# A change to a kernel

A Trainium2 kernel in Tile. Each change is traced through the code before it is run; then its result is given, and at the end why.

## The inputs

From the reference program:

~~~python
D_MODEL = 1024
BATCH = 1
SEQ = 256
DEPTH = 1
N_META = 16
D_MIX = 2 * D_MODEL
SSD_HEAD_DIM = 64
SSD_HEADS = 24
D_SSD = SSD_HEADS * SSD_HEAD_DIM
SSD_GROUPS = 4
SSD_STATE = 128
SSD_CONV = 4
SSD_CHUNK = 128
D_XBC = D_SSD + 2 * SSD_GROUPS * SSD_STATE
D_SC = D_MIX - D_SSD
SC_CONV = 3
D_IN = D_SSD + D_XBC + SSD_HEADS + 3 * D_SC
PEER_HEADS = 8
PEER_KEYS = 128
PEER_EXPERTS = PEER_KEYS * PEER_KEYS
PEER_TOPK = 16
PEER_QDIM = 256
PEER_HALF = PEER_QDIM // 2
PEER_BLOCK = 512
EPS = 1e-6
DEPTH_2 = 2
N_A_LAYERS = DEPTH_2 // 2
N_B_LAYERS = DEPTH_2 - N_A_LAYERS
HG_EXPAND = 128
HG_HEADS = D_MODEL // HG_EXPAND
HG_DV = D_MODEL // HG_HEADS
HG_CHUNK = 32
ATT_HEAD_DIM = 64
ATT_Q_HEADS = D_MODEL // ATT_HEAD_DIM
ATT_KV_HEADS = 2
ATT_GROUP = ATT_Q_HEADS // ATT_KV_HEADS
WINDOW = 128
D_FF = 2816
CONV_WIDTH = 3
F32 = jnp.float32
_drawn_inputs = setup_inputs
def setup_inputs(seed=0):
    out = dict(first_inputs(seed))
    for name, value in second_inputs(seed + 1).items():
        if name != "x":
            out[name + "_2"] = value
    return out
def setup_inputs(seed=0):
    import zlib
    import numpy as np
    out = dict(_drawn_inputs(seed))
    spreads = {}
    factors = {'hg_norm_2': 3.036,
     'hg_lb_logits_2': 7.027,
     'hg_out_norm_2': 5.064,
     'kv_norm_2': 8.0,
     'attn_norm_2': 8.0,
     'attn_sinks_2': 83.793,
     'ffn_norm_2': 2.838,
     'ffn_conv_b_2': 4.368,
     'final_norm_2': 22.842}
    for name, (base, spread) in spreads.items():
        noise = np.random.default_rng([zlib.crc32(name.encode()), seed]).standard_normal(out[name].shape)
        drawn = base * np.exp(spread * noise) if base else spread * noise
        out[name] = __import__('jax').numpy.asarray(drawn.astype(out[name].dtype))
    for name, factor in factors.items():
        out[name] = (out[name] * factor).astype(out[name].dtype)
    return out
~~~

## The kernel

This version passes the check below. Parts that the changes do not touch are left out, as marked.

~~~python
import numpy as np
from contextlib import ExitStack
import concourse.bass as bass
import concourse.tile as tile
from concourse import mybir
import concourse._compat as _compat
def _quiet(msg, *args, **kwargs):
    pass
_compat.warn_once_per_call_stack = _quiet
_compat.log.warn_once_per_call_stack = _quiet
try:
    bass.log.warn_once_per_call_stack = _quiet
except Exception:
    pass
F = mybir.dt.float32
FR = mybir.dt.float32r
U32 = mybir.dt.uint32
I32 = mybir.dt.int32
AF = mybir.ActivationFunctionType
OP = mybir.AluOpType
AX = mybir.AxisListType
EPS = 1e-6
BIG = 1e30
NFF = 22
T0 = 16
_C = {}
def _consts():
    cols, off = [], 0
    def put(name, arr):
        nonlocal off
        arr = np.asarray(arr, np.float32).reshape(128, -1)
        _C[name] = (off, arr.shape[1])
        cols.append(arr)
        off += arr.shape[1]
# ... lines 35 to 40 stand in the diff
    second = off
    lev = [np.eye(128)]
    for l in range(7):
        s = 1 << l
        same = (i[:, None] // (2 * s)) == (i[None, :] // (2 * s))
        lev.append(same & ((i[:, None] // s) % 2 == 0) & ((i[None, :] // s) % 2 == 1))
    put("lev", np.stack(lev, 1))
    d0 = i[:, None] - i[None, :]
    put("dist0", np.where(d0 >= 0, d0, BIG))
    k = np.arange(256)
    d1 = i[:, None] + 128 - k[None, :]
    put("dist1", np.where((d1 >= 0) & (d1 < 128), d1, BIG))
    return np.ascontiguousarray(np.concatenate(cols, 1)), first, second
# ... lines 54 to 67 left out
def layout(inp):
# ... lines 69 to 80 left out
    for what in MIX:
        if what == "d":
            ch.append(A(wdt, 0))
# ... lines 84 to 107 left out
    for base in (2048, 3072):
        for n in range(2):
            for q in range(4):
                ch.append(Bc(w, base + n * 512, q))
# ... lines 112 to 114 left out
    for l in range(2):
        w = g["ffn_w_up_2"][l]
        ch = []
        for i in range(NFF):
            ch.append(A(w, i * 128))
            ch.append(A(w, 2816 + i * 128))
# ... lines 121 to 130 left out
    def cols(x):
        return x.reshape(-1, 128).T
    pv = np.zeros((128, _po), np.float32)
    def put(n, arr):
        c0, wd = _P[n]
        pv[:, c0:c0 + wd] = arr.reshape(128, wd)
    put("ssd_norm", cols(g["ssd_norm_w"][0]))
    put("hg_out_norm", cols(g["hg_out_norm_2"][0]))
# ... lines 139 to 141 left out
    put("conv_w", reord(g["conv_ssd_w"][0]))
    put("conv_b", reord(g["conv_ssd_b"][0][None]))
    put("sc_w", g["conv_sc_w"][0].reshape(3, 4, 128).transpose(2, 1, 0))
    for l in range(2):
        put(f"fw{l}", g["ffn_conv_w_2"][l].reshape(3, NFF, 128).transpose(2, 1, 0))
        put(f"fb{l}", cols(g["ffn_conv_b_2"][l]))
    put("lb", g["hg_lb_logits_2"].reshape(2, 8, 128).transpose(2, 0, 1))
# ... lines 149 to 160 left out
def build(tc, a, out):
    nc = tc.nc
    top = ExitStack()
    with top:
        const = top.enter_context(tc.tile_pool(name="const", bufs=1))
        wsp = top.enter_context(tc.tile_pool(name="wsp", bufs=3))
        ps = top.enter_context(tc.tile_pool(name="ps", bufs=2, space=bass.MemoryType.PSUM))
        dram = top.enter_context(tc.tile_pool(name="dram", bufs=1, space=bass.MemoryType.DRAM))
        small = top.enter_context(tc.tile_pool(name="small", bufs=2))
        AREA = 146.25
        NB = int(AREA * 1024)
        areap = top.enter_context(tc.tile_pool(name="areap", bufs=1, reuse_waits="tile"))
        ring = areap.ring(NB, name="area")
# ... lines 174 to 177 left out
        def place(off, shape, dtype, name):
# ... lines 179 to 186 left out
            return ring.tile([128] + list(shape[1:]), dtype, name=name)
        class Pool:
            def __init__(self, lo, hi, bufs=1):
                self.off, self.hi, self.bufs, self.tags = int(lo * 1024), int(hi * 1024), bufs, {}
            def tile(self, shape, dtype, name=None, tag=None, bufs=None):
                bufs = bufs or self.bufs
                t = self.tags.get(tag or name)
                if t is None:
                    n = 4
                    for d in shape[1:]:
                        n *= d
                    n = (n + 31) // 32 * 32
                    t = self.tags[tag or name] = [[], 0, shape, dtype]
                    for _ in range(bufs):
                        t[0].append(place(self.off, shape, dtype, name))
                        self.off += n
                    assert self.off <= self.hi, (name, self.off, self.hi)
                slots, i, sh, dt_ = t
                assert sh[1:] == shape[1:] and dt_ == dtype, name
                t[1] = i + 1
                x = slots[i % len(slots)]
                return x[:shape[0]] if shape[0] < 128 else x
        V, S, PE, SP = nc.vector, nc.scalar, nc.tensor, nc.sync
# ... lines 210 to 213 left out
        def tt(o, x, y, op):
            V.tensor_tensor(out=o, in0=x, in1=y, op=op)
        def ts(o, x, s1, s2, op0, op1=None):
            if op1 is None:
                V.tensor_scalar(o, x, s1, None, op0=op0)
            else:
                V.tensor_scalar(o, x, s1, s2, op0=op0, op1=op1)
        def stt(o, x, s, y, op0, op1):
            V.scalar_tensor_tensor(o, x, s, y, op0=op0, op1=op1)
        def act(o, i, f, **kw):
            S.activation(o, i, f, **kw)
        def bcast_rows(ap, off, n):
            return bass.AP(tensor=ap.tensor, offset=ap.offset + off, ap=[[0, 128], [1, n]])
        def load_gain(pool, name):
            t = pool.tile([128, 1024], F, name="gain_" + name, bufs=1)
            SP.dma_start(t, bcast_rows(a["gains"], GAINS.index(name) * 1024, 1024))
            return t
        hr = Pool(56, 64)
        hres = hr.tile([128, 2, 1024], F, name="hres")
        xpp = Pool(0, 32, 2)
# ... lines 234 to 237 left out
        V.memset(ones, 1.0)
        warm = small.tile([128, 1], F, name="warm")
        act(warm, ones[:, :1], AF.Square)
        SP.dma_start(hres[:, 0], a["x"][:128])
        SP.dma_start(grow, a["gains"][:1])
        SP.dma_start(cst[:, :128], a["cst"][:, :128])
        SP.dma_start(hres[:, 1], a["x"][128:])
        SP.dma_start(metat, a["meta"])
        pv = const.tile([128, _po], F, name="pv")
        rows = const.tile([128, 88], F, name="rows")
        def C(n):
            o_, w_ = _C[n]
            return cst[:, o_:o_ + w_] if o_ < _CST1 else cst2[:, o_ - _CST2:o_ - _CST2 + w_]
# ... lines 251 to 256 left out
        ident, iota = C("ident"), C("iota")
# ... lines 258 to 268 left out
        raws, hs, ls, spare = {}, {}, {}, {}
        def pump_dma():
            while st["dma"] < min(len(srcs), st["split"] + RAW):
                t = wsp.tile([128, 1024], F, name="raw", tag="raw", bufs=RAW)
                SP.dma_start(t, srcs[st["dma"]])
                raws[st["dma"]] = t
                st["dma"] += 1
        def pump_split():
# ... lines 277 to 279 left out
            if i in spare:
                h, l = (spare[i].tile([128, 1024], FR, name=f"{n}{i}") for n in ("wh", "wl"))
# ... lines 282 to 284 left out
            r = raws.pop(i)
# ... lines 286 to 290 left out
        def pump():
            while st["split"] < min(len(srcs), st["n"] + SA + 1):
# ... lines 293 to 296 left out
        def take():
            n = st["n"]
            st["n"] += 1
            return hs.pop(n), ls.pop(n)
        posts, sides = [], []
        def post(lag, fn):
            posts.append((st["done"] + lag, fn))
        def run_posts(force=False):
            while True:
# ... lines 306 to 308 left out
                for p in due:
                    posts.remove(p)
                    p[1]()
        def add_side(gen, rate=1.0):
            sides.append([gen, rate, 0.0])
        def step_sides():
            for s in list(sides):
                s[2] += s[1]
                while s[2] > 0.0:
                    try:
                        c = next(s[0])
                    except StopIteration:
                        sides.remove(s)
# ... lines 322 to 327 left out
        def drain():
            run_posts(True)
            while sides:
                step_sides()
                run_posts(True)
        def wait(cond):
            while not cond():
# ... lines 335 to 345 left out
        def mm_b(o, hl, xh, xl, k0, sl, first, last, nk=2):
            h, l = (x.rearrange("p (k c) -> p k c", k=nk) for x in hl)
            for j in range(nk):
                mm(o, xh[:, k0 + j, sl], h[:, j], first and j == 0, False)
                mm(o, xh[:, k0 + j, sl], l[:, j], False, False)
                mm(o, xl[:, k0 + j, sl], h[:, j], False, last and j == nk - 1)
        def wb(outs, xh, xl, k0, c0, first, last):
            hl = wnext()
            for t in range(2):
                mm_b(outs[t], hl, xh, xl, k0, slice(c0 + t * 128, c0 + t * 128 + 128), first, last)
            tick()
        def rstd_of(ssq, n, width, np_=128, eps=EPS):
            h = small.tile([128, 8], F, name="rv", bufs=4)[:np_, :n]
            i = small.tile([128, 8], I32, name="rr", bufs=4)[:np_, :n]
            t = small.tile([128, 8], F, name="rt", bufs=4)[:np_, :n]
            r = i.bitcast(F)
            ts(h, ssq, -0.5 / width, -0.5 * eps, OP.mult, OP.add)
            ts(i, h.bitcast(I32), -0.5, float(0x5F3759DF - (1 << 30) - (1 << 22)), OP.mult, OP.add)
            for _ in range(3):
                if n <= 2:
                    for c in range(n):
                        c = slice(c, c + 1)
                        stt(t[:, c], r[:, c], h[:, c], r[:, c], OP.mult, OP.mult)
                        stt(r[:, c], t[:, c], 1.5, r[:, c], OP.add, OP.mult)
                else:
                    tt(t, r, r, OP.mult)
                    tt(t, t, h, OP.mult)
                    stt(r, t, 1.5, r, OP.add, OP.mult)
# ... lines 374 to 391 left out
        def start_next(h, l, c0, nh, between):
            outs = [bank("acc") for _ in range(nh)]
            hls = [take() for _ in range(nh)]
# ... lines 395 to 402 left out
        def scale_of(s2, r):
            rb = rbp.tile([128, 256], F, name="rb")
            if s2 is not None:
                V.tensor_copy(r, rstd_of(s2, 2, 1024))
            p = bank("sm")
            for b in range(2):
                dg = rbp.tile([128, 128], F, name="dg")
                ts(dg, ident, r[:, b:b + 1], None, OP.mult)
# ... lines 411 to 413 left out
        def out_phase(pool, xh, xl, c0, ks, res, sets, nh, rs=None):
# ... lines 415 to 417 left out
            def A(b, n, p):
                cc = slice(n * 512, n * 512 + 512)
                if rs is None:
                    tt(res[:, b, cc], res[:, b, cc], p, OP.add)
                else:
                    stt(res[:, b, cc], p, rs[:, b:b + 1], res[:, b, cc], OP.mult, OP.add)
# ... lines 424 to 431 left out
            pp0 = [bank("acc") for _ in range(2)]
            pp1 = [bank("acc") for _ in range(2)]
# ... lines 434 to 439 left out
            hls = [take() for _ in range(3)]
            def pe(b):
                for i, hl in enumerate(hls):
                    mm_b(pp1[b], hl, xh, xl, 2 * ks[nq - 3 + i], slice(c0 + b * 128, c0 + b * 128 + 128),
# ... lines 444 to 460 left out
            tt(s2, ssb[:, 0], ssb[:, 1], OP.add)
            return outs, s2
        def last_phase(pool, xh, xl, ks, res, rs, gain):
            ssb = small.tile([128, 2, 2], F, name="ssb")
            nq = len(ks)
            def A(b, n, p):
                cc = slice(n * 512, n * 512 + 512)
                stt(res[:, b, cc], p, rs[:, b:b + 1], res[:, b, cc], OP.mult, OP.add)
                sq = pool.tile([128, 512], F, name="sqs", bufs=1)
                act(sq, res[:, b, cc], AF.Square, accum_out=ssb[:, b, n:n + 1])
            pp0 = [bank("acc") for _ in range(2)]
# ... lines 472 to 481 left out
            pp1 = [bank("acc") for _ in range(2)]
# ... lines 483 to 486 left out
            hls = [take() for _ in range(3)]
            for b in range(2):
                for i, hl in enumerate(hls):
                    mm_b(pp1[b], hl, xh, xl, 2 * ks[nq - 3 + i], slice(b * 128, b * 128 + 128), False, i == 2)
                A(b, 1, pp1[b])
                s1 = small.tile([128, 1], F, name="ss1")
                tt(s1, ssb[:, b, 0:1], ssb[:, b, 1:2], OP.add)
                r = rstd_of(s1, 1, 1024)
                act(zg[b], zg[b], AF.Copy, scale=r)
                stt(zg[b, 1], res[:, b, 512:], r, gain[:, 512:], OP.mult, OP.mult)
                for n in range(2):
                    SP.dma_start(out[b * 128:(b + 1) * 128, n * 512:n * 512 + 512], zg[b, 1] if n else zg[b])
        pump_dma()
        SP.dma_start(cst[:, 128:], a["cst"][:, 128:_CST1])
        SP.dma_start(pv, a["pv"])
        SP.dma_start(rows, bcast_rows(a["rows"], 0, 88))
        m1 = Pool(64, AREA)
        cstm = m1.tile([128, _CST2 - _CST1], F, name="cstm")
        SP.dma_start(cstm, a["cst"][:, _CST1:_CST2])
        tri, ugt = (cstm[:, _C[n][0] - _CST1:_C[n][0] - _CST1 + 128] for n in ("tri", "ugt"))
        gmix = [bank("acc") for _ in range(2)]
# ... lines 508 to 511 left out
        V.memset(ss3, 1.0)
        def first_half(x, r, n, c0, np_=128):
            z = xpp.tile([128, 512], F, name="xz", bufs=6)
            stt(z[:np_], x[:np_, n * 512:n * 512 + 512], r, gmix[n][:np_], OP.mult, OP.mult)
# ... lines 516 to 526 left out
        ppz = [bank("acc") for _ in range(2)]
        hls = [take() for _ in range(3)]
        for t in range(2):
            for i in range(3):
                mm_b(ppz[t], hls[i], xTh, xTl, 2 * i, slice(T0 + t * 128, T0 + t * 128 + 128), i == 0, False)
# ... lines 532 to 534 left out
        mx_ = Pool(0, 32)
        m2 = Pool(32, 56, 2)
# ... lines 537 to 552 left out
        V.memset(btok[:, 0], 0.0)
        V.memset(xw[:, 0], 0.0)
        def dt_side(dtr):
# ... lines 556 to 567 left out
            tt(u, pdt3, R("dt_bias")[:, None, :].to_broadcast([128, 3, 24]), OP.add)
            ts(q, u, -1.0, None, OP.mult)
# ... lines 570 to 572 left out
            ts(q, e, 2.0, None, OP.add)
            V.reciprocal(zz.rearrange("p c h -> p (c h)"), q.rearrange("p c h -> p (c h)"))
            tt(zz, zz, e, OP.mult)
            tt(z2, zz, zz, OP.mult)
            ts(q, z2, 2.0 / 19, 2.0 / 17, OP.mult, OP.add)
            yield
            for n in (15, 13, 11, 9, 7, 5, 3, 1):
                tt(q, q, z2, OP.mult)
                ts(q, q, 2.0 / n, None, OP.add)
# ... lines 582 to 584 left out
            V.memset(dt[:, 0], 0.0)
            stt(dt[:, 1:3], u[:, 1:3], 0.0, q[:, 1:3], OP.max, OP.add)
            stt(dt[:16, 0], u[:16, 0], 0.0, q[:16, 0], OP.max, OP.add)
            stt(aa, dt, -1.0, ea[:, None, :].to_broadcast([128, 3, 24]), OP.mult, OP.mult)
            yield
            pd = bank("sm")
            for c in range(2):
                mm(pd[:, c * 24:c * 24 + 24], tri, aa[:, c + 1], True, True)
                mm(pd[:, 48 + c * 24:72 + c * 24], ugt, aa[:, c], True, True)
            mm(pd[:, 96:120], ones, aa[:, 1], True, True)
            yield
            act(ecs.rearrange("p c h -> p (c h)"), pd[:, :48], AF.Exp)
            act(eds.rearrange("p c h -> p (c h)"), pd[:, 48:96], AF.Exp)
# ... lines 598 to 603 stand in the diff
            bc = lambda t, n=128: t[:n, :, None].to_broadcast([n, 6, 64])
            iB, iC, iX = g, 4 + g, 8 + 3 * g
            yield from wait(lambda: flag["dt"] and flag["x"] >= 5 * g + 4)
            pA = bank("tr")
            PE.transpose(pA[:16, :128], xbc[:, iB, :16], ident)
            PE.transpose(pA[:, 128:256], xbc[:, iB, B0], ident)
            pB = bank("tr")
            for j in range(3):
                PE.transpose(pB[:16, j * 128:(j + 1) * 128], xbc[:, iX + j, :16], ident)
            pC = bank("sm")
            mm(pC[:, :128], xbc[:, iB, B0], xbc[:, iC, B0], True, True)
# ... lines 615 to 619 left out
            tt(cbm[:, :, g], pC[:, :256].rearrange("p (c t) -> p c t", c=2),
               tri[:, None, :].to_broadcast([128, 2, 128]), OP.mult)
            def segm(c):
                r = []
                for hf in range(2):
                    m_ = m2.tile([128, 3, 128], F, name="segm", bufs=4)
# ... lines 626 to 628 left out
                    r.append(m_)
# ... lines 630 to 639 left out
            def segs(ms, tag):
                r = []
                for hf in range(2):
# ... lines 643 to 645 left out
                    r.append(p)
                return r
            pl = segs(ms0, "sm")
            ms1 = segm(1)
            yield
            pl += segs(ms1, "tr")
# ... lines 652 to 655 left out
            for p in pl:
                x = m2.tile([128, 3, 128], F, name="lt", bufs=4)
                act(x, p[:, :384].rearrange("p (h t) -> p h t", h=3), AF.Exp)
                lt.append(x)
            yield
            for i in range(4):
                tt(lt[i], lt[i], cbm[:, i // 2, g][:, None, :].to_broadcast([128, 3, 128]), OP.mult)
# ... lines 663 to 666 left out
            pr0 = m2.tile([128, 384], F, name="pr0", bufs=1)
            pr1 = m2.tile([128, 384], F, name="pr1", bufs=1)
            act(pr0, pS0[:, :384], AF.Copy)
            tt(hv(pr1), hv(pS0[:, :384]), bc(etot[:, hh]), OP.mult)
            tt(pr1, pr1, pS1[:, :384], OP.add)
# ... lines 672 to 684 left out
            for c, py, po in ((0, py0, po0), (1, py1, po1)):
                yt = m2.tile([128, 384], F, name="yt")
                tt(hv(yt), hv(po[:, :384]), bc(ecs[:, c, hh]), OP.mult)
                tt(yt, yt, yy[:, c, cc], OP.add)
                tt(yy[:, c, cc], yt, py[:, :384], OP.add)
                yield
            yield from wait(lambda: flag["z"] >= (384 * g + 383) // 512)
            ssg = small.tile([128, 2], F, name="ssg")
            for c in range(2):
                tt(yy[:, c, cc], yy[:, c, cc], zsil[:, c, cc], OP.mult)
                yt = m2.tile([128, 384], F, name="yt")
# ... lines 696 to 708 left out
            for j in range(3):
# ... lines 710 to 713 left out
                stt(mixl[:, k], p, gn, mixh[:, k].bitcast(F), OP.mult, OP.subtract)
# ... lines 715 to 718 left out
        def xbc_chunk(g, j):
            c = (g, 4 + g, 8 + 3 * g, 9 + 3 * g, 10 + 3 * g)[j]
            pp = bank("acc")[:, :272]
            wa(pp, xTh, xTl, 0, 272)
            def fn():
                t = xbc[:, c]
                act(t, pp, AF.Identity, scale=cw[:, c, 3:4], bias=cb[:, c:c + 1])
                for s in (1, 2, 3):
                    stt(t[:, s:], pp[:, :272 - s], cw[:, c, 3 - s:4 - s], t[:, s:], OP.mult, OP.add)
# ... lines 728 to 733 left out
        def z_chunk():
# ... lines 735 to 737 left out
            if q == 0:
                zc["p"] = [bank("acc") for _ in range(2)]
            pp = zc["p"]
            wb(pp, xTh, xTl, 2 * q, T0, q == 0, q == 3)
            if q == 3:
                def fn():
                    for b in range(2):
                        act(zsil[:, b, n * 512:(n + 1) * 512], pp[b], AF.Silu)
                    flag["z"] = n
                post(1, fn)
        def dt_chunk():
# ... lines 749 to 751 left out
            def fn():
                act(dtr, ptd[:24], AF.Copy)
                add_side(dt_side(dtr))
            post(1, fn)
        def sc_chunks(i):
            pc = bank("acc")[:, :258]
            wa(pc, xTh, xTl, T0 - 2, 258)
            cs_ = m2.tile([128, 258], F, name="sccs")
            post(1, lambda pc=pc, cs_=cs_: act(cs_, pc, AF.Copy))
            px = bank("acc")[:, :258]
            wa(px, xTh, xTl, T0 - 2, 258)
            ac = m2.tile([128, 256], F, name="scac")
            def fn(px=px, cs_=cs_, ac=ac, i=i):
                tt(cs_, px, cs_, OP.mult)
                ts(ac, cs_[:, 2:258], scwt[:, i, 2:3], None, OP.mult)
                stt(ac, cs_[:, 1:257], scwt[:, i, 1:2], ac, OP.mult, OP.add)
                stt(ac, cs_[:, 0:256], scwt[:, i, 0:1], ac, OP.mult, OP.add)
            post(1, fn)
            pb = bank("acc")[:, :256]
            wa(pb, xTh, xTl, T0, 256)
            def fn(pb=pb, ac=ac, i=i):
                tt(ac, pb, ac, OP.mult)
# ... lines 774 to 779 stand in the diff
            if what == "d":
                dt_chunk()
            elif what == "Z":
                for _ in range(4):
                    z_chunk()
            elif what == "S":
                sc_chunks(si)
                si += 1
            else:
                for j in range(5):
                    xbc_chunk(int(what), j)
                add_side(ssd_group(int(what)))
        drain()
        xq = Pool(64, 80)
        xqh = xq.tile([128, 8, 256], FR, name="xqh")
        xql = xq.tile([128, 8, 256], FR, name="xql")
        nzp = Pool(32, 56)
        gffn = load_gain(nzp, "g_ffn")
        heads, s2 = out_phase(nzp, mixh, mixl, 0, (6, 7, 0, 1, 2, 3, 4, 5), hres, [(gffn, xqh, xql, 0)], 3)
        hsp = dram.tile([128, 2, 1024], F, name="hsp")
        SP.dma_start(hsp, hres)
        tp = Pool(128, AREA)
        gp = tp
        HA = 96
        ha, hb0, hb1 = Pool(0, 96), Pool(96, 112), Pool(112, 128)
        hparts = {}
        def Hact(j0, j1, t0, t1):
            r = []
            if j0 < min(j1, HA) and t0 < t1:
                if 0 not in hparts:
                    hparts[0] = ha.tile([128, HA, 256], F, name="hactA")
                je = min(j1, HA)
                r.append((slice(0, je - j0), slice(0, t1 - t0), hparts[0][:, j0:je, t0:t1]))
            lo = max(j0, HA)
            for i, p in ((1, hb0), (2, hb1)):
                ts_, te = max(t0, (i - 1) * 128), min(t1, i * 128)
                if lo < j1 and ts_ < te:
                    if i not in hparts:
                        hparts[i] = p.tile([128, 128 - HA, 128], F, name=f"hactB{i}")
                    r.append((slice(lo - j0, j1 - j0), slice(ts_ - t0, te - t0),
                              hparts[i][:, lo - HA:j1 - HA, ts_ - (i - 1) * 128:te - (i - 1) * 128]))
            return r
# ... lines 822 to 829 stand in the diff
        def q_post(c, pp, qs, extra=0):
            def f1():
                act(qs[:, 128:384], pp, AF.Copy)
            def f2():
                p = bank("sm")[:, :256].rearrange("p (b k) -> p b k", b=2)
                for b in range(2):
                    mm(p[:, b], qs[:, 128 + b * 128:256 + b * 128], qs[:, :128], True, True)
                def f3():
                    for b in range(2):
                        act(score(b, c), p[:, b], AF.Copy, scale=rq[:, b:b + 1])
                    ust["sc"].add(c)
# ... lines 841 to 843 left out
        def top16(vals, idxs, src, w, part):
            if part == 0:
                V.max(out=vals[:, 0:8], in_=src)
                V.max_index(out=idxs[:, 0:8], in_max=vals[:, 0:8], in_values=src)
                V.match_replace(out=w, in_to_replace=vals[:, 0:8], in_values=src, imm_value=-3.0e38)
            else:
                V.max(out=vals[:, 8:16], in_=w)
                V.max_index(out=idxs[:, 8:16], in_max=vals[:, 8:16], in_values=w)
        def topk1(tb):
            for c in range(16):
                yield from wait(lambda: c in ust["sc"])
                w = gp.tile([128, 128], F, name="sw", bufs=1)
                for part in range(2):
                    top16(vh[:, c], ih[:, c], score(tb, c), w, part)
                    yield 0.4 if part else 0.6
            ust["topk"] = tb
        def topk2(tb):
            V.tensor_copy(ihf, ih)
            vr = vh.rearrange("p (h s) r -> p h s r", s=2)
            ir = ihf.rearrange("p (h s) r -> p h s r", s=2)
            best = tp.tile([128, 8, 16], F, name="best")
            pos = tp.tile([128, 8, 16], U32, name="pos")
            cd = gp.tile([128, 8, 64], F, name="cdw", bufs=1)
            for r, n, c0, nr in ((0, 16, 0, 1), (1, 8, 16, 1), (2, 5, 24, 1), (3, 4, 29, 1), (4, 3, 33, 1),
                                 (5, 2, 36, 3), (8, 1, 42, 8)):
                shp = [128, 8, nr, n]
                tt(cd[:, :, c0:c0 + nr * n].rearrange("p h (r s) -> p h r s", r=nr),
                   vr[:, :, 0, r:r + nr, None].to_broadcast(shp),
                   vr[:, :, 1, None, :n].to_broadcast(shp), OP.add)
            yield 1.2
            for h in range(8):
                w = gp.tile([128, 128], F, name="sw", bufs=1)
# ... lines 876 to 882 stand in the diff
            pf = vh.rearrange("p (s h) r -> p s h r", s=2)
            V.tensor_copy(place_f, pos)
            ts(pf[:, 0], place_f, -41.0, 0.0, OP.add, OP.max)
            ts(pf[:, 1], place_f, -42.0, 0.0, OP.add, OP.max)
            tt(pf[:, 1], place_f, pf[:, 1], OP.subtract)
            for c0, n in ((16, 16), (24, 8), (29, 5), (33, 4), (36, 3), (38, 2), (40, 2), (42, 2)):
                if c0 < 42:
                    stt(pf[:, 0], place_f, float(c0), pf[:, 0], OP.is_ge, OP.add)
                ts(step_f, place_f, float(c0), float(n), OP.is_ge, OP.mult)
                tt(pf[:, 1], pf[:, 1], step_f, OP.subtract)
                yield 0.5
            yield
            gs_ = tp.tile([128, 8], F, name="gs_")
            V.tensor_reduce(out=gs_, in_=gt, op=OP.add, axis=AX.X)
            V.reciprocal(gs_, gs_)
            tt(gt, gt, gs_[:, :, None].to_broadcast([128, 8, 16]), OP.mult)
            yield
            isel = ih.bitcast(F).rearrange("p (s h) r -> p s h r", s=2)
            for s in range(2):
                for h2 in range(4):
                    eq = gp.tile([128, 8, 64], F, name="cdw", bufs=1)
                    eq = eq.rearrange("p h c -> p (h c)").rearrange("p (h k r) -> p h k r", h=2, k=16)
                    hh = slice(2 * h2, 2 * h2 + 2)
                    tt(eq, iota[:, None, None, :16].to_broadcast([128, 2, 16, 16]),
                       pf[:, s, hh, :, None].to_broadcast([128, 2, 16, 16]), OP.is_equal)
                    yield 0.6
                    tt(eq, eq, ir[:, hh, s, None, :].to_broadcast([128, 2, 16, 16]), OP.mult)
# ... lines 910 to 921 stand in the diff
                if pm is not None:
                    q4, pg = pm
                    J = ust["J"]
                    tsl = (q4 * 4, q4 * 4 + 4)
                    for jj, _, hv_ in Hact(0, J, *tsl):
                        hv_ = hv_.rearrange("p j t -> p t j")
                        tt(hv_, pg[:, :, jj], hv_, OP.mult)
                    ust["T"] = q4 * 4 + 4
                    late = (pg, J, tsl)
                    pm = None
                else:
                    late = None
                if ab is not None:
                    q4, A_, B_ = ab
                    pg = bank("sm").rearrange("p (t j) -> p t j", t=4)
                    for j in range(4):
                        mm(pg[:, j], A_[:, j], B_[:, j], True, True)
                    pm = (q4, pg)
                    ab = None
                if t4 < tb * 32 + 32:
                    oA = gp.tile([128, 4, 128], F, name="oA", bufs=2)
# ... lines 943 to 948 stand in the diff
                    ab = (t4, oA, oB)
                if late is not None and late[1] < 128:
                    pg, J, tsl = late
# ... lines 952 to 977 stand in the diff
            SP.dma_start(qs[:, :128], a["sk"][c])
            return qs
        rq = rstd_of(s2, 2, 1024)
        def u_norm():
            for b in range(2):
                for n in range(2):
                    cc = slice(n * 512, n * 512 + 512)
                    z = nzp.tile([128, 512], F, name="xz", bufs=4)
                    stt(z, hres[:, b, cc], rq[:, b:b + 1], gffn[:, cc], OP.mult, OP.mult)
                    tr_half(z, n, xTh, xTl, T0 + b * 128)
                    yield
        add_side(u_norm())
        add_side(peer_side())
        for c in range(16):
            qs = sk_load(c)
            if c < 3:
                q_post(c, heads[c][:, :256], qs, c)
                if c == 2:
                    run_posts()
            else:
                pp = bank("acc")[:, :256]
                wa(pp, xqh, xql, 0, 256)
                q_post(c, pp, qs)
# ... lines 1001 to 1014 stand in the diff
            if j2 == 46:
                while ust["topk"] < 1:
                    step_sides()
            pp = bank("acc").rearrange("p (j t) -> p j t", j=2)
            for j in range(2):
                wa(pp[:, j], xTh, xTl, T0, 256)
# ... lines 1021 to 1032 stand in the diff
            wts[j2] = (wth, wtl)
        def v_mm(j, hl, t, ns=(0, 1)):
            h, l = hl
            wth, wtl = (x[:, j % 2, t * 128:t * 128 + 128] for x in wts[j // 2])
            for n in ns:
                c_ = slice(n * 512, n * 512 + 512)
                mm(pacc[t * 2 + n], wth, h[:, c_], j == 0, False)
                mm(pacc[t * 2 + n], wth, l[:, c_], False, False)
            for n in ns:
                c_ = slice(n * 512, n * 512 + 512)
                mm(pacc[t * 2 + n], wtl, h[:, c_], False, j == 127)
        b2 = Pool(0, 62)
        gn = {}
        w_split(0)
        for j in range(125):
            if j == 97:
# ... lines 1049 to 1051 left out
                SP.dma_start(hold, hsp)
                SP.dma_start(cst2, a["cst"][:, _CST2:])
# ... lines 1054 to 1067 left out
        hls = [take() for _ in range(3)]
        nzp = Pool(50, 62)
        rbp = Pool(60, 62.25)
        ssv = small.tile([128, 2, 2, 2], F, name="ssv")
        zs = {}
        def v_A(b, n):
            cc = slice(n * 512, n * 512 + 512)
            tt(hold[:, b, cc], hold[:, b, cc], pacc[b * 2 + n], OP.add)
# ... lines 1076 to 1079 left out
        def v_C(b, n):
            cc = slice(n * 512, n * 512 + 512)
# ... lines 1082 to 1110 left out
        tt(s12, ssv[:, :, 0], ssv[:, :, 1], OP.add)
        e1 = small.tile([128, 2], F, name="e1")
        ts(e1, s12[:, 0], EPS, 1024 * EPS * EPS, OP.mult, OP.add)
        tt(e1, e1, s12[:, 1], OP.add)
        rh = small.tile([128, 2], F, name="rh")
        V.tensor_copy(rh, rstd_of(e1, 2, 1024, eps=0.0))
# ... lines 1117 to 1121 left out
        lev = C("lev").rearrange("p (l t) -> p l t", l=8)
        hg = Pool(62.25, AREA)
# ... lines 1124 to 1130 left out
        tt(lbe, lbl, lbm[:, None, :].to_broadcast([128, 2, 8]), OP.subtract)
        act(lbe, lbe, AF.Exp)
        tt(lbm, lbe[:, 0], lbe[:, 1], OP.add)
        V.reciprocal(lbm, lbm)
        tt(lb, lbe[:, 0], lbm, OP.mult)
        ts(lb1, lb, -1.0, 1.0, OP.mult, OP.add)
# ... lines 1137 to 1141 left out
        HQ, HK, HF, HC, HX = {}, {}, {}, {}, {}
# ... lines 1143 to 1146 left out
        SC2 = [[hg.tile([128, 4, 128], F, name=f"sc{hb}{b}") for b in range(2)] for hb in range(2)]
        SCALE = 128.0 ** -0.5
        hf = {"q": -1, "v": -1, "g": -1, "o": -1}
        def f_post(h, pp):
            hb, hi = divmod(h, 4)
            def f1():
                tt(HF[hb][:, hi], pp, rb, OP.mult)
                act(HF[hb][:, hi], HF[hb][:, hi], AF.Sigmoid)
            def f2():
                ts(HF[hb][:, hi], HF[hb][:, hi], lb1[:, h:h + 1], lb[:, h:h + 1], OP.mult, OP.add)
            post(1, f1)
            post(2, f2)
        def q_post2(h, pp):
            hb, hi = divmod(h, 4)
            def f1():
                tt(HC[hb][:, hi], pp, rb, OP.mult)
# ... lines 1163 to 1165 left out
        def lev_pe(key, qry):
            r = []
            for b in range(2):
# ... lines 1169 to 1172 left out
                r.append(p.rearrange("p (h t) -> p h t", h=4))
            return r
        def lev_put(hb, l, pr):
            m_ = lev[:, l][:, None, :].to_broadcast([128, 4, 128])
            for b in range(2):
                if l == 0:
                    tt(SC2[hb][b], pr[b], m_, OP.mult)
                else:
                    V.copy_predicated(SC2[hb][b], m_.bitcast(U32), pr[b])
        def hg_batch(hb):
            yield from wait(lambda: hf["q"] >= 4 * hb + 3)
            ts(HK[hb], HF[hb], -1.0, 1.0, OP.mult, OP.add)
            ts(HC[hb], HC[hb], SCALE, None, OP.mult)
# ... lines 1186 to 1190 left out
            T = fl(HF[hb])
            for l in range(7):
# ... lines 1193 to 1197 left out
                Tv = T.rearrange("p (m two) -> p m two", two=2)
                qv = fl(HQ[hb]).rearrange("p (m two s) -> p m two s", two=2, s=s)
                kv = fl(HK[hb]).rearrange("p (m two s) -> p m two s", two=2, s=s)
                tt(qv[:, :, 1], qv[:, :, 1], Tv[:, :, 0, None].to_broadcast([128, m, s]), OP.mult)
                tt(kv[:, :, 0], kv[:, :, 0], Tv[:, :, 1, None].to_broadcast([128, m, s]), OP.mult)
                if l < 6:
                    Tn = hg2.tile([128, 512], F, name="hT", bufs=2)[:, :m]
                    tt(Tn, Tv[:, :, 0], Tv[:, :, 1], OP.mult)
                    T = Tn
# ... lines 1207 to 1213 left out
        def hg_outs(hb):
            yield from wait(lambda: hf["v"] >= hb)
            po = []
            for b in range(2):
                p = bank("sm")
                for i in range(4):
                    vs = slice((hb * 4 + i) * 128, (hb * 4 + i + 1) * 128)
# ... lines 1221 to 1224 left out
                po.append(p)
            yield
            ss8 = small.tile([128, 2, 4], F, name="ss8")
            cc = slice(hb * 512, (hb + 1) * 512)
# ... lines 1229 to 1234 left out
            for b in range(2):
                tt(h4(oo[:, b, cc]), h4(po[b]), r[:, b, :, None].to_broadcast([128, 4, 128]), OP.mult)
            yield
            yield from wait(lambda: hf["g"] >= hb)
            for b in range(2):
                tt(oo[:, b, cc], oo[:, b, cc], gsil[:, b, cc], OP.mult)
            for k2 in (2 * hb, 2 * hb + 1):
# ... lines 1242 to 1249 left out
                stt(ol[:, 2 * k2:2 * k2 + 2], p, gn, hh.bitcast(F), OP.mult, OP.subtract)
        def hg_side():
            yield from hg_batch(0)
            yield from hg_batch(1)
            yield from hg_outs(0)
            yield from hg_outs(1)
        add_side(hg_side(), 1.15)
        for i in range(16):
            if i < 3:
                pp = heads[i][:, :256]
            else:
                pp = bank("acc")[:, :256]
                wa(pp, xTh, xTl, T0, 256)
            (q_post2 if i % 8 >= 4 else f_post)(4 * (i // 8) + i % 4, pp)
            if i == 2:
                run_posts()
        for key, dst, fn in (("v", vt, AF.Copy), ("g", gsil, AF.Silu)):
            for n in range(2):
                pp = [bank("acc") for _ in range(2)]
                for q in range(4):
                    wb(pp, xTh, xTl, 2 * q, T0, q == 0, q == 3)
                def f1(key=key, dst=dst, fn=fn, n=n, pp=pp):
                    for b in range(2):
                        act(dst[:, b, n * 512:(n + 1) * 512], pp[b], fn, scale=rh[:, b:b + 1])
# ... lines 1274 to 1277 left out
        def ffn(l, heads, rb):
            f1 = Pool(62.25, 112.25)
# ... lines 1280 to 1283 left out
            def gate_post(i, pg, cv):
                def p1_():
# ... lines 1286 to 1288 left out
                    for s in (1, 2):
                        stt(cv[:, s:], gs_[:, :256 - s], fw[:, i, 2 - s:3 - s], cv[:, s:], OP.mult, OP.add)
# ... lines 1291 to 1298 left out
            for i in range(NFF):
                cv = f1.tile([128, 256], F, name="cv", bufs=4)
                for j in range(2):
                    c = 2 * i + j
                    if c < 3:
                        pp = heads[c][:, :256]
                    else:
                        pp = bank("acc")[:, :256]
                        wa(pp, xTh, xTl, T0, 256)
                    (val_post if j else gate_post)(i, pp, cv)
# ... lines 1309 to 1314 left out
        kvp = Pool(112.25, 128.25)
        kvh = kvp.tile([128, 8, 256], FR, name="kvh")
        kvl = kvp.tile([128, 8, 256], FR, name="kvl")
        heads, s2 = out_phase(Pool(128.25, AREA), fh, fl_, 0, tuple(range(NFF // 2)), hres,
# ... lines 1319 to 1321 left out
        at = Pool(62.25, 116)
        at2 = Pool(132, AREA, 2)
# ... lines 1324 to 1331 left out
        def attn_pair(i, qT):
            slope = [2.0 ** (-8.0 * (i + 1) / 16), 2.0 ** (-8.0 * (8 + i + 1) / 16)]
            sc = at.tile([128, 2, 384], F, name="asc", bufs=3)
            pss = []
            for s in range(2):
                pr = slice(s * 64, s * 64 + 64)
# ... lines 1338 to 1340 left out
                pss.append(p)
            yield
            for s in range(2):
                sl = float(-np.float32(slope[s]))
                stt(sc[:, s], dist, sl, pss[s][:, :384], OP.mult, OP.add)
            sk = R("sinks")[:, i:i + 9:8]
            mx = at2.tile([128, 2, 2], F, name="amx")
            V.tensor_reduce(out=mx[:, :, 0], in_=sc[:, :, :128], op=OP.max, axis=AX.X)
            V.tensor_reduce(out=mx[:, :, 1], in_=sc[:, :, 128:], op=OP.max, axis=AX.X)
            skb = sk[:, :, None].to_broadcast([128, 2, 2])
# ... lines 1351 to 1354 left out
            ts(nm, mx, -1.0, None, OP.mult)
            act(es, es, AF.Exp)
            dn = at2.tile([128, 2, 2], F, name="adn")
            for s in range(2):
                act(sc[:, s, :128], sc[:, s, :128], AF.Exp, bias=nm[:, s, 0:1], accum_out=dn[:, s, 0:1])
                act(sc[:, s, 128:], sc[:, s, 128:], AF.Exp, bias=nm[:, s, 1:2], accum_out=dn[:, s, 1:2])
            yield
            tt(dn, dn, es, OP.add)
            V.reciprocal(dn.rearrange("p a b -> p (a b)"), dn.rearrange("p a b -> p (a b)"))
            for s in range(2):
                ts(sc[:, s, :128], sc[:, s, :128], dn[:, s, 0:1], None, OP.mult)
                ts(sc[:, s, 128:], sc[:, s, 128:], dn[:, s, 1:2], None, OP.mult)
            pts = []
            for s in range(2):
                p = bank("tr")
                for j in range(3):
                    PE.transpose(p[:, j * 128:(j + 1) * 128], sc[:, s, j * 128:(j + 1) * 128], ident)
                pts.append(p)
# ... lines 1373 to 1377 left out
            for s in range(2):
                vs = slice(s * 64, s * 64 + 64)
# ... lines 1380 to 1388 left out
        def attn_side():
            for i in range(8):
                yield from wait(lambda: i in qTs)
                yield from attn_pair(i, qTs.pop(i))
        def v_side():
# ... lines 1394 to 1397 left out
            for b in range(2):
                ts(vtok[:, b], p[:, b * 128:(b + 1) * 128], ra[:, b:b + 1], None, OP.mult)
        add_side(v_side())
        add_side(attn_side(), 3.0)
        for i in range(8):
            pq = bank("acc")[:, :256]
            wa(pq, xTh, xTl, T0, 256)
            def f1(i=i, pq=pq):
                qT = at.tile([128, 256], F, name="aq", bufs=8)
                stt(qT, pq, 0.125, rb, OP.mult, OP.mult)
# ... lines 1408 to 1410 left out
        nzp = Pool(50, 60)
# ... lines 1412 to 1415 left out
        spare[len(srcs) - 2] = spare[len(srcs) - 1] = Pool(112.5, 132)
        last_phase(Pool(132, AREA), fh, fl_, tuple(range(NFF // 2)), hres, rf, gn["final_norm"])
def kernel(**inputs):
    import concourse.bacc as _bacc
    from concourse.bass_utils import run_bass_kernel_spmd as _run
# ... lines 1421 to 1431 left out
~~~

## The check

Each version is built for the chip and then run in the instruction-level simulator with its race detector on. The run must end, and the outputs must be finite and agree with the reference within bounds. A version can fail by a data race, a semaphore race, a deadlock, NaN or inf, wrong values, a read of memory that it has not written, or a refusal by the build. The simulator fills memory that was never written with NaN and refuses most reads of bytes that still belong to an earlier tile. Tile gives a tile its slot at its first write; tiles of one tag take their slots in the order in which the code first writes them, while other ready work may be reordered; a deadlock over slots is found when the kernel is built.

## Change 1, to the kernel above

~~~diff
--- before.py
+++ after.py
@@ -35,6 +35,7 @@
     i = np.arange(128)
     put("ident", np.eye(128))
     put("iota", np.broadcast_to(i[None, :], (128, 128)))
+    put("row", i[:, None])
     first = off
     put("tri", i[:, None] <= i[None, :])
     put("ugt", i[:, None] > i[None, :])
@@ -598,6 +599,15 @@
             act(etot, pd[:, 96:120], AF.Exp)
             flag["dt"] = True
         B0, B1 = slice(T0, T0 + 128), slice(T0 + 128, T0 + 256)
+        gtab = dram.tile([128 * 128 * 128, 1], F, name="gtab")
+        gtv = gtab.rearrange("(a c) o -> a (c o)", a=128)
+        zero = m2.tile([128, 256], F, name="zero", bufs=1)
+        V.memset(zero, 0.0)
+        def zero_side():
+            for i in range(16):
+                yield
+                SP.dma_start(gtv[:, i * 1024:(i + 1) * 1024].rearrange("a (k c) -> a k c", k=4),
+                             zero[:, None, :].to_broadcast([128, 4, 256]))
         def ssd_group(g):
             cc = slice(g * 384, (g + 1) * 384)
             hh = slice(6 * g, 6 * g + 6)
@@ -774,6 +784,7 @@
                 act(mixh[:, 12 + i], ac, AF.Copy)
             post(1, fn)
             post(2, lambda ac=ac, i=i: tt(mixl[:, 12 + i], ac, mixh[:, 12 + i].bitcast(F), OP.subtract))
+        add_side(zero_side(), 0.5)
         z_chunk()
         si = 0
         for what in MIX[1:]:
@@ -822,8 +833,10 @@
         vh = tp.tile([128, 16, 16], F, name="vh")
         ih = tp.tile([128, 16, 16], U32, name="ih")
         ihf = tp.tile([128, 16, 16], F, name="ihf")
-        idxT = tp.tile([128, 3, 256], F, name="idxT")
-        ust = {"J": 0, "T": 0, "sc": set(), "topk": -1}
+        idxT = tp.tile([128, 3, 128], F, name="idxT")
+        gplace = tp.tile([128, 128], I32, name="gplace")
+        gval = tp.tile([128, 8, 16], F, name="gval")
+        ust = {"J": 0, "T": 128, "sc": set(), "topk": -1}
         scores = Pool(112, 128).tile([128, 32, 128], F, name="scores")
         def score(tb, c):
             return scores[:, tb * 16 + c]
@@ -876,7 +889,7 @@
                 for part in range(2):
                     top16(best[:, h], pos[:, h], cd[:, h, :50], w[:, :50], part)
                 yield 0.7
-            gt = tp.tile([128, 8, 16], F, name="gt")
+            gt = gval if tb == 0 else tp.tile([128, 8, 16], F, name="gt")
             tt(gt, best, best[:, :, 0:1].to_broadcast([128, 8, 16]), OP.subtract)
             act(gt, gt, AF.Exp)
             place_f, step_f = best, pos.bitcast(F)
@@ -910,12 +923,29 @@
                     yield 0.6
                     V.tensor_reduce(out=isel[:, s, hh], in_=eq, op=OP.add, axis=AX.X, negate=(s == 0))
                     yield 0.6
+            if tb == 0:
+                pl = ihf.rearrange("p (s h) r -> p s (h r)", s=2)[:, 0]
+                flat = lambda t: t.rearrange("p h r -> p (h r)")
+                ts(pl, flat(isel[:, 0]), -16384.0, C("row"), OP.mult, OP.add)
+                stt(gplace, flat(isel[:, 1]), 128.0, pl, OP.mult, OP.add)
+                scatter()
+                return
             pt = bank("tr")
             for j, src in enumerate((isel[:, 0], isel[:, 1], gt)):
                 PE.transpose(pt[:, j * 128:(j + 1) * 128], src.rearrange("p h r -> p (h r)"), ident)
             yield
-            V.tensor_copy(idxT[:, :, tb * 128:(tb + 1) * 128],
-                          pt[:, :384].rearrange("p (j t) -> p j t", j=3))
+            V.tensor_copy(idxT, pt[:, :384].rearrange("p (j t) -> p j t", j=3))
+        def scatter():
+            for h in range(8):
+                head = []
+                for r in range(16):
+                    c = slice(h * 16 + r, h * 16 + r + 1)
+                    ins = nc.gpsimd.indirect_dma_start(
+                        out=gtab, out_offset=bass.IndirectOffsetOnAxis(ap=gplace[:, c].bitcast(U32), axis=0),
+                        in_=gval[:, h, r:r + 1], in_offset=None, compute_op=OP.add)
+                    for other in head:
+                        tc.declare_no_dep(ins.ins, other.ins, reason="other places")
+                    head.append(ins)
         def g_side(tb):
             ab, pm = None, None
             for t4 in range(tb * 32, tb * 32 + 34):
@@ -943,6 +973,7 @@
                     oB = gp.tile([128, 4, 128], F, name="oB", bufs=2)
                     for j in range(4):
                         t = t4 * 4 + j
+                        t -= tb * 128
                         act(oA[:, j], iota, AF.Square, bias=idxT[:, 0, t:t + 1])
                         ts(oB[:, j], iota, idxT[:, 1, t:t + 1], idxT[:, 2, t:t + 1], OP.is_equal, OP.mult)
                     act(oA, oA, AF.Relu, scale=-1.0, bias=ones[:, 0:1])
@@ -952,26 +983,15 @@
                     for jj, _, hv_ in Hact(J, 128, *tsl):
                         act(hv_.rearrange("p j t -> p t j"), pg[:, :, J + jj.start:J + jj.stop], AF.Copy)
                 yield 1.2 + 0.004 * ust["J"]
-        def alternate(g1, g2):
-            gens = [g1, g2]
-            while gens:
-                for g in list(gens):
-                    try:
-                        c = next(g)
-                        yield c
-                    except StopIteration:
-                        gens.remove(g)
         def paced(gen, rate):
             for c in gen:
                 yield (1.0 if c is None else c) / rate
         def peer_side():
             yield from paced(topk1(0), 1.3)
             yield from paced(topk2(0), 1.3)
-            def second():
-                yield from topk1(1)
-                yield from topk2(1)
-            yield from paced(alternate(g_side(0), second()), 1.4)
-            yield from paced(g_side(1), 1.6)
+            yield from paced(topk1(1), 1.1)
+            yield from paced(topk2(1), 1.1)
+            yield from paced(g_side(1), 1.25)
         skp = Pool(0, 16, 8)
         def sk_load(c):
             qs = skp.tile([128, 384], F, name="qs")
@@ -1001,14 +1021,15 @@
         def u_post(j2, pp):
             def f1():
                 T = ust["T"]
-                if T > 0:
-                    act(pp[:, :, :T], pp[:, :, :T], AF.Gelu)
+                if T > 128:
+                    act(pp[:, :, 128:T], pp[:, :, 128:T], AF.Gelu)
                     def f2():
-                        for _, tsl, hv_ in Hact(2 * j2, 2 * j2 + 2, 0, T):
-                            tt(hv_, pp[:, :, tsl], hv_, OP.mult)
+                        for _, tsl, hv_ in Hact(2 * j2, 2 * j2 + 2, 128, T):
+                            tt(hv_, pp[:, :, 128 + tsl.start:128 + tsl.stop], hv_, OP.mult)
                     post(1, f2)
-                for _, tsl, hv_ in Hact(2 * j2, 2 * j2 + 2, T, 256):
-                    act(hv_, pp[:, :, T + tsl.start:T + tsl.stop], AF.Gelu)
+                for t0, t1 in ((0, 256),) if T == 128 else ((0, 128), (T, 256)):
+                    for _, tsl, hv_ in Hact(2 * j2, 2 * j2 + 2, t0, t1):
+                        act(hv_, pp[:, :, t0 + tsl.start:t0 + tsl.stop], AF.Gelu)
                 ust["J"] = 2 * j2 + 2
             post(1, f1)
         for j2 in range(64):
@@ -1021,12 +1042,24 @@
             u_post(j2, pp)
         drain()
         wp = Pool(128, 136, 2)
-        spare[333] = Pool(136, AREA)
+        spare[333] = Pool(136, 144)
+        gtp = Pool(144, AREA, 2)
+        gts = {}
+        def g_load(j2):
+            gts[j2] = gtp.tile([128, 2, 128], F, name="gts")
+            SP.dma_start(gts[j2].rearrange("p j t -> p (j t)"), gtv[:, j2 * 256:(j2 + 1) * 256])
+        g_load(0)
+        g_load(1)
         pacc = [bank("acc") for _ in range(4)]
         wts = {}
         def w_split(j2):
             wth = wp.tile([128, 2, 256], FR, name="wth")
             wtl = wp.tile([128, 2, 256], FR, name="wtl")
+            g = gts.pop(j2)
+            for _, tsl, hv_ in Hact(2 * j2, 2 * j2 + 2, 0, 128):
+                tt(hv_, hv_, g, OP.mult)
+            if j2 + 2 < 64:
+                g_load(j2 + 2)
             for _, tsl, hv_ in Hact(2 * j2, 2 * j2 + 2, 0, 256):
                 act(wth[:, :, tsl], hv_, AF.Copy)
                 tt(wtl[:, :, tsl], hv_, wth[:, :, tsl].bitcast(F), OP.subtract)
~~~

### Trace

1. The hunks, in order.
- `_consts`: a column `row` (128×1) goes before `first`; `_CST1` and later offsets move by one.
- After `B0, B1`: DRAM tile `gtab` [2097152,1], view `gtv` [128,16384], SBUF tile `zero` [128,256] in `m2`, generator `zero_side` with 16 SP DMAs.
- `add_side(zero_side(), 0.5)` before the MIX loop.
- `tp`: `idxT` shrinks to [128,3,128]; `gplace` I32 [128,128] and `gval` [128,8,16] are new; `ust["T"]` starts at 128.
- `topk2`: `gt` is `gval` for tb 0; tb 0 computes `pl` and `gplace`, calls `scatter()`, returns.
- `scatter`: 128 GpSimd indirect accumulating DMAs into `gtab`, with `declare_no_dep` inside each head.
- `g_side`: `t -= tb * 128`. `alternate` and `g_side(0)` go; pacing changes.
- `u_post`: tokens 0..127 get plain Gelu.
- `spare[333]` shrinks to 136..144; `gtp` 144..146.25, two slots; `g_load`; a multiply in `w_split`.

2. The constant. `row` sits at offset 256, below `first` = 257, so `C("row")` reads `cst`. It is loaded by `SP.dma_start(cst[:, 128:], a["cst"][:, 128:_CST1])`. `tri` and `ugt` use `_C[n][0] - _CST1`, so they shift with it. The shape of `cst` and the definition of `_CST1` are left out.

3. Zeroing. `V.memset(zero, 0.0)` writes the tile before any DMA reads it. Trip i covers columns i·1024..i·1024+1023: trip 0 covers 0..1023, trip 15 covers 15360..16383, so each element is named once. The step-0 dimension is on the source, not on the destination, and it stays within the partition. The Trainium skill, "DMA: Bandwidth & Descriptors", allows a repeating source. `drain()` after the MIX loop exhausts `zero_side`, so all 16 DMAs are traced before `nzp = Pool(32, 56)` takes over those bytes and before `scatter`. No `declare_no_dep` touches them, so Tile's write-after-write edges on `gtab` stand. `m2` grows by 1024 B; the total is not formed here.

4. Space in the area. In `tp` (18688 B from 128 KiB to 146.25 KiB), `idxT` falls from 3072 to 1536 B, and `gplace` and `gval` add 512 B each: net −512 B. `gtp` holds 2 × 1024 = 2048 B of 2304. `spare[333]` needs `wh` and `wl`, 2 × 4096 = 8192 B, and Pool(136, 144) is exactly 8192; the assert is `self.off <= self.hi`, which holds. `gtp` begins at 16384 B into `tp`'s range and is created after the second `drain()`, when `peer_side` is finished.

5. The index. In `g_side`, `oA` is Relu(1 − (iota + bias)²), and `negate=(s == 0)` makes `isel[:, 0]` = −i1. `mm(pg[:, j], A_[:, j], B_[:, j])` puts i1 on partitions and i2 on columns, so `Hact` is [i1, i2, t]. The new place is i1·16384 + row + i2·128, which is `gtv[i1, i2*128 + t]`. The largest value is 127·16384 + 127·128 + 127 = 2097151: in bounds and below 2^24, exact in fp32. `g_load(j2)` reads columns j2·256..+255, that is i2 = 2·j2, 2·j2+1 and all 128 tokens, matching `hv_` [128,2,128]. For j2 = 48 `Hact(96,98,0,128)` yields only `hparts[1]`; for j2 = 0 only `hparts[0]`. One part each, shapes equal.

6. Does `pl` destroy live data? It overwrites half of `ihf`, last read through `ir` in the `isel` loop just above. `topk2(1)` rewrites `ihf` by `V.tensor_copy(ihf, ih)`. `gval` and `gplace` are written only for tb 0, so the DMAs' sources are not rewritten under those names. `pl` and `gplace` are written by VectorE instructions on SBUF at partition 0; the I32 output is a conversion of whole numbers.

7. The scatter, within one DMA. Partition p writes place ≡ p mod 128, so the 128 indices are distinct, as the same DMA page demands. Accumulation is issued from GpSimd, the queue that page requires, with fp32 on both sides and no PSUM operand.

8. The scatter, between DMAs. `head = []` resets per h. Head 0: r = 0 declares nothing, r = 15 declares 15 pairs. The edges from head 1 to head 0 remain, and each instruction keeps its edges to every DMA of earlier heads. Two heads may pick one expert for a token; those accumulates are ordered. Inside a head, the 16 accumulates keep no edge among them on `out=gtab`. Can two touch the same bytes? Different tokens differ in p. For one token the places are (i1, i2) pairs from 16 positions among 50 candidates. `match_replace` removes the first eight before the second `max`, so positions differ, and each position decodes to its own rank pair, whose keys come from the same `top16`. Places are distinct unless exact fp32 ties make `max_index` repeat an index; the Trainium skill does not say how ties resolve. The unordered DMAs touch disjoint bytes.

9. `g_side(1)` alone. t4 runs 32..65; t = 128 − 128 = 0 at t4 = 32, and 63·4+3−128 = 127 at the last producing trip. `ust["T"]` becomes 132 after q4 = 32 and 256 after q4 = 63. `idxT` is written by `topk2(1)` first. Early trips: `Hact(0, J, 128, 132)` multiplies rows that `u_post` wrote, since with T = 128 it writes tokens 0..255; `late` copies the gates for rows J..127.

10. `u_post` at T = 200, j2 = 50: Gelu in place on `pp[:, :, 128:200]`; `Hact(100,102,128,200)` gives `tsl` 0..72, read at 128..200. The ranges (0,128) and (200,256) get Gelu directly. At T = 256 the second range is empty through `t0 < t1` and `ts_ < te`. T and J are read and set inside the same `f1`, as before. ScalarE and VectorE share `pp`'s bank through one tile, which Tile serializes.

11. Aliasing with `scores`. `hb1` and `scores` both occupy 112..128 KiB; `hactB2` is created at j2 = 48 or by `late` in `g_side(1)`. The loop `while ust["topk"] < 1: step_sides()` at j2 = 46 ends the score reads first, and `g_side(1)` follows `topk1(1)`. The removal of `alternate` removes no wait: each `wait` lives in `topk1`. `hb0` lies in 96..112, clear of `scores`.

12. `gts` slots. `g_load(0)`, `g_load(1)` take slots 0, 1. `w_split(0)` pops slot 0, traces the multiply, then `g_load(2)` rewrites slot 0; the read is traced first, so the write-after-read edge exists. `w_split(61)` loads 63; 62 and 63 load nothing. The remaining `w_split` calls are left out. `g_load` reads `gtab` after all scatters by tracked edges. SP blocks on these waits with weight loads behind, but the scatter needs nothing queued later on SP, and the multiply is traced earlier: no cycle. Tokens 0..127 are multiplied once, before the split.

13. Weighing. No fault certain on every schedule appears. Open items are the 1024 B in `m2` and the handling of the indirect DMA operands by the builder. The riskiest new access is the group of 16 accumulates on `gtab` with no edge among them; it is closed by `stt(gplace, flat(isel[:, 1]), 128.0, pl, OP.mult, OP.add)` giving distinct places and by `head = []` keeping heads ordered. The forecast is a pass, with a race report on `gtab` the next most likely result.

Verdict before the run: it passes the check (chance of passing: 66 in 100).

### Result

The version failed with a data race.

~~~text
RaceCondition: Single-core race (core 0)
READ(gtab_275) without proper synchronization with prior op WRITE(gtab_275) that updates DMASW7_49 to 128, but this READ only waited on DMASW7_49 >= 112. Both are SDMA packets (numbered per (queue, engine) ring, over the whole run, in the order their producers registered them): prior is packet #63 on SWDGE queue 0 (qPoolDynamic) engine 13; current is packet #66 on SWDGE queue 0 (qPoolDynamic) engine 13: same ring (engine 13), but no packet from #63 up to (not including) #66 carries DMB, and a bit on the later packet itself orders nothing before it. Remedy: DMB on the earlier packet (or one bet [cut]
Prior Instruction I-4429 :  PL DMACopy wait:S[DMASW7_49]>=112 out=[dt.float32@gtab_275_set:[[1, 2097152], [1, 1]]] in=[dt.float32@gval_2674_set+63:[[128, 128], [1, 1]], dt.uint32@gplace_2673_set+63:[[128, 128], [1, 1]], R[Pool_last_index_4427]] queue=qPoolDynamic mode=Copy oob_is_err=True cce_op=AluOpType.add single_packet=False ant_dge_precooked=False  update:S[DMASW7_49]+=16
Current Instruction I-4441 :  PL DMACopy wait:S[DMASW2_49]>=128 out=[dt.float32@gtab_275_set:[[1, 2097152], [1, 1]]] in=[dt.float32@gval_2674_set+67:[[128, 128], [1, 1]], dt.uint32@gplace_2673_set+67:[[128, 128], [1, 1]], R[Pool_last_index_4439]] queue=qPoolDynamic mode=Copy oob_is_err=True cce_op=AluOpType.add single_packet=False ant_dge_precooked=False  update:S[DMASW2_49]+=16
~~~

## Trying a fix

Head 4's DMA I-4441 (`gval` +67, r = 3) reads `gtab` for its accumulate without awaiting head 3's last DMA I-4429 (+63, r = 15). I-4441 lists only `DMASW2_49` >= 128; its known count of `DMASW7_49` is 112, while I-4429 brings it to 128. The remedy text is cut. `head` never held I-4429, so step 8's kept edge is absent. Likely Tile's history keeps only the newest write over all of `gtab`: r = 3 then depends just on r = 2, and `declare_no_dep` removes that edge together with the path to head 3. Ring order does not put a later read after an earlier write. Heads may share a place, so completed accumulates must precede later ones. Dropping `declare_no_dep` restores that chain, also for `g_load`; re-declaring only one edge per head would leave other predecessors open.

~~~diff
--- before.py
+++ after.py
@@ -938,13 +938,9 @@
         def scatter():
             for h in range(8):
-                head = []
                 for r in range(16):
                     c = slice(h * 16 + r, h * 16 + r + 1)
-                    ins = nc.gpsimd.indirect_dma_start(
+                    nc.gpsimd.indirect_dma_start(
                         out=gtab, out_offset=bass.IndirectOffsetOnAxis(ap=gplace[:, c].bitcast(U32), axis=0),
                         in_=gval[:, h, r:r + 1], in_offset=None, compute_op=OP.add)
-                    for other in head:
-                        tc.declare_no_dep(ins.ins, other.ins, reason="other places")
-                    head.append(ins)
         def g_side(tb):
             ab, pm = None, None
~~~

Each of the 128 accumulates again conflicts with the one before it on all of `gtab`, so Tile should make it wait for the full completion count, and `g_load` follows the last. Equal places in two heads, and even repeated places within one head, then add up in turn. No tile or byte is added, and no wait can close a cycle, since the chain runs only backwards. The remaining risk is a later fault in `g_load` or the slots of `gts`, hidden until now. Chance of passing: 80 in 100.

The patched version passed the check.

The run confirms that without `declare_no_dep` no race on `gtab` is left; the patched version was not run on a chip. The patch cures the fault but adds more order than needed: the 16 accumulates inside a head, whose places are distinct barring ties, give up their overlap. "`head` never held I-4429" is false: `head.append(ins)` put it in head 3's list, and `head = []` then dropped it. How Tile keeps its history remains inferred.

## Why change 1 failed

The deciding rule is in the Trainium skill, "DMA: Bandwidth & Descriptors": an accumulate reads its destination and writes it later, and nothing holds the bytes in between. Another write that lands there is lost, so the later DMA has to be ordered after the earlier one's completion; sharing a ring is not enough. In the failing version a chip could drop gate values where two heads chose one expert for a token and their DMAs overlap (not run).

Before the change there was no `gtab`: gates of tokens 0..127 went through `idxT` and `g_side(0)`, with no accumulating DMA.

The trace in hindsight. Step 8 went wrong: "each instruction keeps its edges to every DMA of earlier heads." It assumed that Tile draws an edge to every earlier writer of `gtab`, and nothing printed states this.

The step itself noted that two heads may pick one expert for a token, and its "those accumulates are ordered" is false with it. So is its "The unordered DMAs touch disjoint bytes": it was argued for one head only, while the message shows DMAs of heads 3 and 4 unordered, and these may share a place. No line of `scatter` adds an order for r > 0, and `head = []` merely resets a list. Step 13 therefore cited as a closing line one that orders nothing.

Step 12, "`g_load` reads `gtab` after all scatters by tracked edges", rests on the same assumption and is likely false for the failing version (not run). Step 3's "write-after-write edges on `gtab` stand" is equally unproven there for r > 0. The patched version leaves both to Tile's own edges, now uncut along the chain. The counts in steps 3, 4 and 5 hold.

To carry over. When `declare_no_dep` cuts the edges among a group of DMAs that write one tile, check for every member, not only the first, what still orders it after each earlier access outside the group that may conflict with it on the same bytes. Check likewise what orders each later access after the members with which it may conflict.
